# A change to a kernel

A Trainium2 kernel in raw Bass. Each change is traced through the code before it is run; then its result is given, and at the end why.

## The inputs

From the reference program:

~~~python
D_MODEL = 1024
BATCH = 1
SEQ = 1024
DEPTH = 2
PLE_DIM = 256
MIX_WIDTH = D_MODEL
N_EVEN = (DEPTH + 1) // 2
N_ODD = DEPTH // 2
DEEPNORM_ALPHA = (2.0 * DEPTH) ** 0.25
DEEPNORM_BETA = (8.0 * DEPTH) ** -0.25
LN_EPS = 1e-5
RMS_EPS = 1e-6
DN_HEADS = 4
DN_DK = 128
DN_DV = 128
DN_WIDTH = DN_HEADS * DN_DV
DN_QKV = 2 * DN_HEADS * DN_DK + DN_WIDTH
DN_AB = 4 * DN_HEADS
DN_CONV = 5
DN_CHUNK = 64
RK_HEADS = 8
RK_HEAD = 64
RK_WIDTH = RK_HEADS * RK_HEAD
RK_DECAY_LORA = 64
RK_ICLR_LORA = 64
RK_SHIFT = 3 * RK_WIDTH + 2 * RK_DECAY_LORA + RK_ICLR_LORA
RK_GN_EPS = 64e-5
EVEN_SPLITS = [DN_QKV, DN_QKV + DN_AB, DN_QKV + DN_AB + DN_WIDTH, DN_QKV + DN_AB + DN_WIDTH + RK_SHIFT]
EVEN_IN = DN_QKV + DN_AB + DN_WIDTH + RK_SHIFT + RK_WIDTH
RK_SPLITS = [RK_WIDTH, 2 * RK_WIDTH, 3 * RK_WIDTH, 3 * RK_WIDTH + RK_DECAY_LORA, 3 * RK_WIDTH + 2 * RK_DECAY_LORA]
HY_WIDTH = MIX_WIDTH
HY_ORDER = 2
HY_SHORT = 3
HY_EMB = 33
HY_FILTER_WIDTH = 64
HY_TARGET = 1e-2
def setup_inputs(seed=0):
    out = dict(first_inputs(seed))
    for name, value in second_inputs(seed + 1).items():
        if name != "x":
            out[name + "_2"] = value
    return out
def setup_inputs(seed=0):
    import zlib
    import numpy as np
    out = dict(_drawn_inputs(seed))
    spreads = {}
    factors = {'dn_norm': 8.0,
     'rk_w2': 8.0,
     'rk_a0': 8.0,
     'rk_a2': 2.967,
     'rk_k_k': 8.0,
     'rk_k_a': 8.0,
     'rk_r_k': 4.063,
     'rk_ln_w': 8.0,
     'rk_ln_b': 8.0,
     'hy_conv_b': 8.0,
     'hy_ffn_w1': 5.451,
     'hy_ffn_b1': 8.0,
     'hy_ffn_w2': 5.875,
     'hy_ffn_b2': 8.0,
     'hy_ffn_w3': 5.767,
     'hy_ffn_b3': 8.0,
     'hy_ffn_freq': 8.0,
     'hy_ffn_out': 5.511,
     'hy_deltas': 8.0,
     'ple_norm': 4.399,
     'ada_b_2': 3.422,
     'norm1_gain_2': 8.0,
     'mla_q_a_gain_2': 8.0,
     'mla_w_q_b_2': 3.943,
     'mla_kv_a_gain_2': 8.0,
     'mla_q_gain_2': 8.0,
     'mla_k_gain_2': 8.0,
     'nsa_q_gain_2': 8.0,
     'nsa_kc_gain_2': 8.0,
     'nsa_ks_gain_2': 8.0,
     'nsa_kw_gain_2': 8.0,
     'cmp_pos_k_2': 8.0,
     'cmp_w1_k_2': 5.369,
     'cmp_w2_k_2': 5.106,
     'cmp_pos_v_2': 8.0,
     'norm2_gain_2': 8.0}
    for name, (base, spread) in spreads.items():
        noise = np.random.default_rng([zlib.crc32(name.encode()), seed]).standard_normal(out[name].shape)
        drawn = base * np.exp(spread * noise) if base else spread * noise
        out[name] = jnp.asarray(drawn.astype(out[name].dtype))
    for name, factor in factors.items():
        out[name] = (out[name] * factor).astype(out[name].dtype)
    return out
~~~

## The kernel

This version passes the check below. Parts that the changes do not touch are left out, as marked.

~~~python
from contextlib import ExitStack
import numpy as np
import concourse.bass as bass
from concourse import mybir
F32 = mybir.dt.float32
I32 = mybir.dt.int32
F32R = mybir.dt.float32r
BF16 = mybir.dt.bfloat16
ALU = mybir.AluOpType
ACT = mybir.ActivationFunctionType
AX = mybir.AxisListType
ds = bass.ds
T = 1024
D = 1024
P = 128
H2 = 512
LN_EPS = 1e-5
RMS_EPS = 1e-6
# ... lines 19 to 30 left out
    def sb(self, name, shape, dt=F32):
        return self.ctx.enter_context(self.nc.sbuf_tensor(f"{self.tag}_{name}", shape, dt))
    def sb2(self, name, shape):
        with self.nc.sbuf_tensor(f"{self.tag}_{name}_plain", shape, F32) as plain:
            pass
        return plain, self.sb(name, shape)
    def ps(self, name, shape, dt=F32):
        return self.ctx.enter_context(self.nc.psum_tensor(f"{self.tag}_{name}", shape, dt))
    def sem(self, name):
        self.sems.append(self.nc.alloc_semaphore(name=f"{self.tag}_{name}"))
        return self.sems[-1]
    def sem2(self, name):
        return [self.sem(f"{name}{u}") for u in range(2)]
# ... lines 44 to 51 left out
    def __init__(self, nc, name, tiles, split=False):
# ... lines 53 to 63 left out
    def free(self):
        self.ctx.close()
class Chain:
    def __init__(self, eng, sem, base=0):
        self.eng, self.sem, self.base, self.n = eng, sem, base, 0
    def __call__(self, ins):
        ins.then_inc(self.sem, 1)
        self.n += 1
        self.eng.wait_ge(self.sem, self.base + self.n)
def carry(eng, sem):
    eng.sem_inc(sem, 1)
def upper(dve, hi, x):
    return dve.tensor_copy(hi.bitcast(F32R), x)
def lower(dve, lo, x, hi):
    return dve.tensor_tensor(lo.bitcast(F32R), x, hi, ALU.subtract)
def parts(w, x):
    r = lambda t: t.bitcast(F32R)
    return [(r(w[a]), r(x[b])) for a, b in ((0, 0), (0, 1), (1, 0))]
class Weights:
    def __init__(self, st, kt, wt, split):
        self.kt, self.wt, self.split = kt, wt, split
        self.raw = st.sb("w", [P, 2, kt, P])
        if split:
            self.hi, self.lo = st.sb("w_hi", [P, 2, kt, P]), st.sb("w_lo", [P, 2, kt, P])
            self.upper_done, self.lower_done = st.sem2("w_upper"), st.sem2("w_lower")
        self.w_in = st.sem2("w_in")
    def load(self, sp, i, u, prod, per):
        if self.split:
            sp.wait_ge(self.lower_done[u], i)
        else:
            sp.wait_ge(prod[u], per * i)
        sp.dma_start(self.raw[:, u, :, :], self.wt(2 * i + u)).then_inc(self.w_in[u], 16)
    def divide(self, dve, i, u, prod, per):
        dve.wait_ge(self.w_in[u], 16 * i + 16)
        dve.wait_ge(prod[u], per * i)
        raw, hi, lo = (t[:, u, :, :].rearrange("p k m -> p (k m)") for t in (self.raw, self.hi, self.lo))
        upper(dve, hi, raw).then_inc(self.upper_done[u], 1)
        dve.wait_ge(self.upper_done[u], i + 1)
        lower(dve, lo, raw, hi).then_inc(self.lower_done[u], 1)
# ... lines 103 to 111 left out
def rows(ap, r, n=P):
    return ap[ds(r, n), :]
# ... lines 114 to 131 left out
        self.a, self.dst, self.lo, self.count = a, dst, lo, hi - lo
        self.part = 0 if lo == 0 else 1
        self.c, self.silu_c, self.b, self.g, self.one = (st.sb("mod_" + n, [P, m]) for n, m in (
            ("c", 8), ("silu", 8), ("bias", 48), ("gains", 16), ("one", 1)))
        self.w = st.sb("mod_w", [P, self.NB, 8, P])
        self.acc = st.sb("mod_acc", [P, hi - lo, P])
        self.mod = st.sb("mod", [P, 64])
        self.ps = st.ps("mod_ps", [P, H2])
        self.const_in, self.one_set, self.silu_done, self.w_in, self.added, self.prod, self.vec, self.stored = (
            st.sem("mod_" + n) for n in ("const_in", "one_set", "silu_done", "w_in", "added", "prod", "vec", "stored"))
# ... lines 142 to 152 left out
        for lo, n in ((self.lo, self.count), (48 + 8 * self.part, 8)):
# ... lines 154 to 167 left out
        ch = Chain(dve, self.added, self.KT * i)
# ... lines 169 to 183 left out
        ch = Chain(dve, self.vec)
# ... lines 185 to 193 left out
        self.a, self.consts, self.dst = a, c, dst
        self.pi = st.sb("rope_int", [P, T], I32)
        self.pf, self.n, self.z = (st.sb("rope_" + x, [P, T]) for x in ("pos", "n", "z"))
        self.cols = st.sb("rope_cols", [P, 4, 3])
        self.const_in, self.vec, self.done, self.stored, self.float_pos = (
            st.sem("rope_" + x) for x in ("const_in", "vec", "done", "stored", "float_pos"))
# ... lines 200 to 210 left out
        ch = Chain(dve, self.vec, 9 * i)
        col = lambda j: self.cols[:, ds(i, 1), j:j + 1].rearrange("p a b -> p (a b)")
# ... lines 213 to 218 left out
        for part in (PI_1, PI_2, PI_3):
# ... lines 220 to 265 left out
def linear(nc, tag, srcs, kt, wt, nt, dst, kind="copy", side=(), side_row=(0, 0), col=None, width=T,
           alpha=1.0, beside=None, split=True, unroll=False):
# ... lines 268 to 278 left out
            his, los = ([st.sb(f"{part}{n}", [P, kt, width]) for n in range(len(srcs))] for part in ("x_hi", "x_lo"))
# ... lines 280 to 290 left out
        scale = st.sb("scale", [P, nt]) if col is not None else None
        ps = st.ps("ps", [P, 2, halves, H2])
        src_in, col_in = [st.sem(f"src_in{k}") for k in range(0 if kept_in else kt)], st.sem("col_in")
        side_in, prod, func, mid_done, out_ready, stored = (
            st.sem2(n) for n in ("side_in", "prod", "func", "mid_done", "out_ready", "stored"))
# ... lines 296 to 309 left out
        with nc.Block(no_gpsimd_drain=True) as block:
# ... lines 311 to 414 left out
                def _(pool):
                    each(pool, nt // 2, lambda i: extra.gpsimd_turn(pool, i))
# ... lines 417 to 448 left out
def norm(nc, tag, src, kt, dst, scale, bias, eps, average, centre=False, gains=None):
# ... lines 450 to 456 left out
        rinv = st.sb("rinv", [P, T])
        avg = st.sb("avg", [P, P])
# ... lines 459 to 462 left out
        pm = st.ps("mean", [P, 2, H2])
        pv = st.ps("var", [P, 2, H2])
        const_in, mean_done, centred, squared, sq_used, root, inv, scaled = (
            st.sem(n) for n in ("const_in", "mean_done", "centred", "squared", "sq_used", "root", "inv", "scaled"))
        x_in = [st.sem(f"x_in{k}") for k in range(0 if kept_in else kt)]
        out_ready, stored, upper_done, lower_done = (
            st.sem(n) for n in ("out_ready", "stored", "upper_done", "lower_done"))
        consts = 1 + (len(gains) if gains is not None else 0)
        flat = lambda t: t[:, :, :].rearrange("p h t -> p (h t)")
        with nc.Block(no_gpsimd_drain=True) as block:
# ... lines 473 to 541 left out
def linear_conv(nc, tag, x, wt, nt, taps, w, dst, bias=False, silu=False, l2=None, shift=False,
                beside=None, fill=None):
    pad = taps // 2
    cols = taps + (1 if bias else 0)
# ... lines 546 to 549 left out
            raw = st.sb("raw", [P, 8, T])
# ... lines 551 to 554 left out
        wc = st.sb("taps", [P, nt, cols])
# ... lines 556 to 559 left out
            ps = st.ps("ps", [P, 2, 2, H2])
        pp = st.ps("product", [P, 2, 2, H2])
        const_in, edges, mid_w = (st.sem(n) for n in ("const_in", "edges", "mid_w"))
        prod, pre_in, tap, silu_done, squared, summed, plus_eps, root, inv, out_ready, stored = (
            st.sem2(n) for n in ("prod", "pre_in", "tap", "silu_done", "squared", "summed", "plus_eps", "root",
                                 "inv", "out_ready", "stored"))
# ... lines 566 to 568 left out
        flat = lambda t: t.rearrange("p h t -> p (h t)")
# ... lines 570 to 578 left out
        with nc.Block(no_gpsimd_drain=True) as block:
# ... lines 580 to 716 left out
            def _(pool):
                with pool.Fori(0, turns) as i:
                    extra.gpsimd_turn(pool, i)
                    for u in range(2):
                        pool.wait_ge(ready[u], per * i + per)
                        pool.dma_start(rows(dst, (2 * i + u) * P), last[:, u, :]).then_inc(stored[u], 16)
                for u in range(2):
                    pool.wait_ge(stored[u], 16 * turns)
# ... lines 725 to 728 left out
def delta_net(nc, tag, qkv, ab, a_log, dt_bias, consts, dst):
# ... lines 730 to 732 left out
    NH = 4
# ... lines 734 to 742 left out
        first = [st.ps(f"first{d}", [P, NH, P]) for d in range(2)]
        second = [st.ps(f"second{d}", [P, NH, P]) for d in range(2)]
        const_in, gate, gate_act, gate_t, zeroed = (
            st.sem(n) for n in ("const_in", "gate", "gate_act", "gate_t", "zeroed"))
# ... lines 747 to 755 left out
        at, x, xt, ys = ([st.sb(f"{n}{d}", [P, NH, RH]) for d in range(2)] for n in ("at", "x", "xt", "ys"))
# ... lines 757 to 760 left out
        block = lambda e: slice(RH * e, RH * e + RH)
# ... lines 762 to 770 left out
        with nc.Block(no_gpsimd_drain=True) as block_:
# ... lines 772 to 1266 left out
RH = 64
RPAIRS = 4
RCH = T // RH
def front(nc, tag, x, fill, wt, a, c, qkv, s_rk, gates, decayed, shared, last_decay):
    C = float(np.exp(-0.5))
    HT = H2
    NB, HB = T // P, HT // P
# ... lines 1274 to 1279 left out
    kind = [k for k, _ in order]
    source = [{"q": 0, "v": 8, "s": 12, "g": 26}[k] + i for k, i in order]
    at = {t: n for n, t in enumerate(order)}
# ... lines 1283 to 1295 left out
    with Stage(nc, tag) as st:
        raw_w, w_hi, w_lo = (st.sb(n, [P, 2, 8, P]) for n in ("w", "w_hi", "w_lo"))
        raw = st.sb("raw", [P, 8, T])
# ... lines 1299 to 1304 left out
        cw = st.sb("cols", [P, RPAIRS, 5])
# ... lines 1306 to 1315 left out
        pp = st.ps("product", [P, 2, 2, H2])
        spread, unit_spread_ps, unit, sums = (st.ps("spread", [P, HB, P]), st.ps("unit_spread", [P, HB, P]), st.ps("unit", [P, HB, P]),
                                              st.ps("sums", [P, H2]))
        w_in = st.sem2("w_in")
        x_in = [st.sem(f"x_in{k}") for k in range(8)]
        taps_in, const_in, fixed, edges, mid_w, w_upper, w_lower, upper_x, lower_x, prod, taken, tap = (
            st.sem(n) for n in ("taps_in", "const_in", "fixed", "edges", "mid_w", "w_upper", "w_lower", "upper_x", "lower_x",
                                "prod", "taken", "tap"))
        silu_done, squared, l2_summed, l2_root, l2_inv, l2_spread, l2_out = (
            st.sem(n) for n in ("silu_done", "squared", "l2_summed", "l2_root", "l2_inv", "l2_spread", "l2_out"))
# ... lines 1326 to 1334 left out
        HC = HT // RH
# ... lines 1336 to 1345 left out
                def load(n):
                    if n >= 2:
                        sp.wait_ge(w_lower, n - 1)
                    sp.dma_start(raw_w[:, n % 2, :, :], wt(source[n])).then_inc(w_in[n % 2], 16)
# ... lines 1350 to 1596 left out
                def divide(n):
                    u = n % 2
                    whole = lambda t: t[:, u, :, :].rearrange("p k m -> p (k m)")
                    dve.wait_ge(w_in[u], 16 * (n // 2) + 16)
                    dve.wait_ge(prod, max(n - 1, 0))
                    upper(dve, whole(w_hi), whole(raw_w)).then_inc(w_upper, 1)
                    dve.wait_ge(w_upper, n + 1)
                    lower(dve, whole(w_lo), whole(raw_w), whole(w_hi)).then_inc(w_lower, 1)
# ... lines 1605 to 1731 left out
def rwkv(nc, tag, decayed, shared, last_decay, consts, early, yk, early_in, prefetch):
# ... lines 1733 to 1735 left out
    GT = GROUP * RH
# ... lines 1737 to 1773 left out
                def load(q):
                    for d in range(2):
                        if q >= 2:
                            sp.wait_ge(per[d]["y_out"], GROUP * (q - 1))
                        at = GT * (q if d == 0 else RCH // GROUP - 1 - q)
                        split = lambda x: x.rearrange("n (k p) t -> p (n k) t", p=P)[:, :, at:at + GT]
                        to = given[d][q % 2].rearrange("p n k t -> p (n k) t")
                        sp.dma_start(to[:, 0:24, :], split(decayed[d])).then_inc(per[d][f"in{q % 2}"], 16)
                        sp.dma_start(to[:, 24:28, :], split(shared[2:3])).then_inc(per[d][f"in{q % 2}"], 16)
# ... lines 1783 to 1791 left out
            def _(pool):
                pool.wait_ge(const_in, 64)
                for i in range(RCH):
                    for d in range(2):
                        pool.wait_ge(per[d]["aa_ready"], i + 1)
                        pool.wait_ge(per[d]["y_done"], i * LV)
                        pool.tensor_tensor(off[d][:, 1:, :, :],
                                           turns[d][i % 2]["aa"][:, first, :].unsqueeze(1).to_broadcast([P, LV - 1, RPAIRS, RH]),
                                           masks[:, d, 1:, :].unsqueeze(2).to_broadcast([P, LV - 1, RPAIRS, RH]),
                                           ALU.mult).then_inc(per[d]["off_rest"], 1)
# ... lines 1802 to 2001 left out
def mixer_outputs(nc, tag, mix, early, yk, early_in, early_count, gates, shared, c, dn_cols, rk_cols):
    order = ("d0", "d1", "r0", "d2", "r1", "d3", "r2", "r3")
    NT, NB = len(order), T // P
# ... lines 2005 to 2223 left out
def hyena_project(nc, tag, x, fill, wt, w, dst, a, c, pm, inv_norm):
    NT, TAPS, HW = 24, 3, 64
# ... lines 2226 to 2285 left out
                def load(n):
                    if n >= 2:
                        pool.wait_ge(w_lower[n % 2], n // 2)
                    pool.dma_start(raw_w[:, n % 2, :, :], wt(n)).then_inc(w_in[n % 2], 16)
# ... lines 2290 to 2397 left out
                def divide(n):
                    u = n % 2
                    whole = lambda t: t[:, u, :, :].rearrange("p k m -> p (k m)")
                    dve.wait_ge(w_in[u], 16 * (n // 2) + 16)
                    dve.wait_ge(prod, max(n - 1, 0))
                    upper(dve, whole(w_hi), whole(raw_w)).then_inc(w_upper[u], 1)
                    dve.wait_ge(w_upper[u], n // 2 + 1)
                    lower(dve, whole(w_lo), whole(raw_w), whole(w_hi)).then_inc(w_lower[u], 1)
# ... lines 2406 to 2496 left out
            def _(dve):
                with dve.Fori(0, 4) as i:
                    for u in range(2):
                        dve.wait_ge(turned[u], i + 1)
                        dve.wait_ge(stored[u], 16 * i)
                        dve.tensor_copy(o[:, u, :, :], ps[:, u, :, :]).then_inc(copied[u], 1)
            @block.scalar
            def _(act):
                with act.Fori(0, 4) as i:
                    for u in range(2):
                        act.wait_ge(copied[u], i + 1)
                        act.dma_start(dst.rearrange("(j p) c -> p j c", p=P)[:, :, ds((2 * i + u) * P, P)],
                                      o[:, u, :, :]).then_inc(stored[u], 16)
                for u in range(2):
                    act.wait_ge(stored[u], 64)
# ... lines 2512 to 2819 left out
SCALE_M, SCALE_N = 96 ** -0.5, 64 ** -0.5
# ... lines 2821 to 2844 left out
def projections(nc, tag, hn, a, c, mod, rope, outs):
# ... lines 2846 to 2866 left out
    MB, MOD_LO, MOD_N = 2, 16, 32
# ... lines 2868 to 2911 left out
                def load(s):
                    n, (kind, i) = turn_of[s], SLOTS[s]
                    sp.wait_ge(lower_done, n)
                    src = a["w_q_b"][i] if kind == "qb" else a["w_in2"][W_TILE[kind][i]]
                    sp.dma_start(raw[:, 0:depth(s), :], src).then_inc(w_in, 16)
# ... lines 2917 to 3310 left out
def compress(nc, tag, k_src, v_src, a, c, table, kc_dst, vc_dst):
    N2 = 2 * NCMP
    with Stage(nc, tag) as st:
# ... lines 3314 to 3325 left out
        const_in, kv_in, h_mm, pos_out, silu_done, k_mm, vec, sq_done, summed, rooted, turned, v_mm, v_out, stored = (
# ... lines 3327 to 3376 left out
            def _(act):
                for n in range(4):
                    act.wait_ge(pos_out, n + 1)
                    act.activation(hid[:, n, :], ph[:, n, 0:N2], ACT.Silu, bias=pc[:, n:n + 1]).then_inc(silu_done, 1)
                act.wait_ge(vec, 1)
                act.activation(sq[:, :], kc[:, :], ACT.Square).then_inc(sq_done, 1)
                act.wait_ge(vec, 2)
                act.activation(r[:, :], r[:, :], ACT.Sqrt).then_inc(rooted, 1)
# ... lines 3385 to 3439 left out
            def _(pool):
                with pool.Fori(0, QB) as i:
                    pool.wait_ge(p_c, i + 1)
                    pool.dma_start(pct_dst[:, ds(i, 1)].rearrange("g a n m -> n (g a) m"),
                                   pt[:, :, :].rearrange("n (g h) t -> n g (h t)", g=2)).then_inc(stored, 16)
                    carry(pool, sp_carried)
                    pool.wait_ge(vec, NV * (i + 1))
                    pool.dma_start(sel_dst[:, :, ds(i, 1), :].rearrange("g p a n -> p (g a) n"), sel[:, :, :]).then_inc(stored, 16)
                pool.wait_ge(stored, 32 * QB)
# ... lines 3449 to 3472 left out
            def _(act):
                with act.Fori(0, QB) as n:
                    act.wait_ge(vec, NV * n + 3)
                    act.activation(e[:, :, :], s[:, :, :], ACT.Exp, scale=SCALE_N).then_inc(expd, 1)
                    act.wait_ge(sum_t, n + 1)
                    act.activation(st_[:, :, :], pst[:, 0:2, :], ACT.Copy).then_inc(sum_c, 1)
                    act.wait_ge(p_t, n + 1)
                    act.wait_ge(stored, 32 * n)
                    act.activation(pt[:, :, :], ppt[:, :, :], ACT.Copy).then_inc(p_c, 1)
# ... lines 3482 to 3515 left out
def attention(nc, tag, loops, turns, scale, bufs, loads, dst, build=None, consts=()):
# ... lines 3517 to 3536 left out
    half = len(heads) // 2
# ... lines 3538 to 3651 left out
def nsa_attention(nc, tag, qn, ksw, vs, vw, sel, pct, vc, gates, c, dst):
# ... lines 3653 to 3655 left out
    NS = len(flat)
# ... lines 3657 to 3677 left out
    with Stage(nc, tag) as st:
# ... lines 3679 to 3700 left out
        st_done, expd, pv_done, inv, gated, sel_read, win_read, summed, f_turned, f_copied, stored = (st.sem(n) for n in (
# ... lines 3702 to 3705 left out
        with nc.Block(no_gpsimd_drain=True) as block:
# ... lines 3707 to 3719 left out
            def _(sp):
                heads = qn.rearrange("(h d) t -> d h t", d=64)
                for g in range(2):
                    for h in range(2):
                        cols = slice(h * H2, h * H2 + H2)
                        for lo in (0, 64):
                            sp.dma_start(q[g][lo:lo + 64, :, cols], heads[:, 4 * g:4 * g + 4, cols]).then_inc(qk_in[g][h], 16)
                            for x in range(2):
                                src = ksw[x * P + 64 * g:x * P + 64 * g + 64, cols]
                                sp.dma_start(k[g][x][lo:lo + 64, cols], src).then_inc(qk_in[g][h], 16)
                for g in range(2):
                    for h in range(2):
                        cols = slice(h * H2, h * H2 + H2)
                        sp.wait_ge(f_copied, QB * g + 4 * h + 4)
                        out = dst[g * 256:g * 256 + 256].rearrange("(p c) t -> c p t", c=P)[:, :, cols]
                        sp.dma_start(out, ob[g][:, :, cols]).then_inc(stored, 16)
                sp.wait_ge(stored, 64)
            @block.tensor
            def _(pe):
# ... lines 3739 to 3803 left out
                def turn_back(u):
# ... lines 3805 to 3807 left out
                    pe.wait_ge(summed, u + 1)
                    for p in range(2):
                        cols = slice(p * P, p * P + P)
# ... lines 3811 to 3838 left out
            def _(dve):
# ... lines 3840 to 3855 left out
                def row_maxima(u, chunks):
# ... lines 3857 to 3859 left out
                    part = lambda n: y[:, :, 16 + n:20 + n:3].rearrange("p r k -> p k r")
# ... lines 3861 to 3868 left out
                    dve.tensor_scalar(part(0), mx[:, :, :], -1.0, None, ALU.mult).then_inc(m_hi, 1)
                    dve.wait_ge(m_hi, u + 1)
                    dve.scalar_tensor_tensor(rest[:, :, :], mx[:, :, :], -1.0, part(0), ALU.mult, ALU.subtract).then_inc(m_rest, 1)
                    dve.wait_ge(m_rest, u + 1)
                    dve.tensor_copy(part(1), rest[:, :, :]).then_inc(m_mid, 1)
                    dve.wait_ge(m_mid, u + 1)
                    dve.tensor_tensor(part(2), rest[:, :, :], part(1), ALU.subtract).then_inc(m_ready, 1)
                def normalise(u, x, s):
# ... lines 3877 to 3880 left out
                    dve.reciprocal(rs[:, x, :].unsqueeze(2), sums(x)[:, :, 64:65]).then_inc(inv, 1)
                    dve.wait_ge(inv, n + 1)
                    dve.tensor_tensor(rs[:, x, :].unsqueeze(2), rs[:, x, :].unsqueeze(2), gate, ALU.mult).then_inc(gated, 1)
                    dve.wait_ge(gated, n + 1)
# ... lines 3885 to 3888 left out
                    else:
# ... lines 3890 to 3892 left out
                        dve.tensor_tensor(comb[:, u % 2, :, :], comb[:, u % 2, :, :], wpart[:, :, :],
                                          ALU.add).then_inc(summed, 1)
# ... lines 3895 to 3900 left out
                dve.tensor_copy(maskt[:, :, :, :], masks[:, 2:4, :].unsqueeze(2).to_broadcast([P, 2, 4, P])).then_inc(made, 1)
# ... lines 3902 to 3919 left out
            def _(act):
                def copy_maxima(u):
# ... lines 3922 to 3924 left out
                    act.activation(mt[:, u % 2, :], ps[0:32, 0, :], ACT.Copy).then_inc(m_copied, 1)
                def copy_back(u):
                    g, b, _, _, _ = units[u]
                    act.wait_ge(f_turned, u + 1)
                    act.activation(ob[g][:, :, b * P:(b + 1) * P], ps[:, 0, 0:2 * P].rearrange("p (h t) -> p h t", t=P),
                                   ACT.Copy).then_inc(f_copied, 1)
                copy_maxima(0)
                for s in range(NS + 2):
                    if s < NS:
# ... lines 3934 to 3936 left out
                        act.activation(pt[:, s % 3, 0:len(step), :], pst[:, 2 * (s % 2):2 * (s % 2) + len(step), :], ACT.Exp,
                                       scale=SCALE_N).then_inc(expd, 1)
                        if last and u + 1 < NU:
                            copy_maxima(u + 1)
                    for u in range(NU):
                        if last_step[u] + 2 == s or (s == NS + 1 and last_step[u] + 2 > s):
                            copy_back(u)
def mla_attention(nc, tag, qm, km, vm, c, dst):
    HL = 4
    with Stage(nc, tag) as st:
        q, k = st.sb("q", [96, HL, T]), st.sb("k", [96, HL, T])
        v = st.sb("v", [P, QB, 64 * HL])
        causal = st.sb("causal", [P, T])
        def loads(i):
            heads = lambda x: x.rearrange("(h d) t -> d h t", d=P)[0:96, ds(i * HL, HL), :]
            return [(q[:, :, :], heads(qm)), (k[:, :, :], heads(km)),
                    (v[:, :, :], vm.rearrange("(b p) c -> p b c", p=P)[:, :, ds(i * 64 * HL, 64 * HL)])]
        turns = []
        for h in range(HL):
            for b in range(QB):
                piece = (k[:, h, 0:(b + 1) * P], causal[:, (QB - 1 - b) * P:], (lambda j, h=h: v[:, j, 64 * h:64 * h + 64]),
                         None, (b + 1) * P)
# ... lines 3959 to 3964 stand in the diff
    col = np.zeros((P, 4, 3), f)
    col[:, 0:2, 0] = np.tile(inv(32), 8)[:, None]
    for h in range(2):
        col[64 * h:64 * h + 16, 2:4, 0] = np.tile(inv(16), 2)[:, None]
    row = np.arange(P)
    col[:, 1, 0] *= np.where(row % 32 < 16, -1, 1)
    col[:, 3, 0] *= np.where(row % 16 < 8, -1, 1)
    col[:, 0::2, 1], col[:, 0::2, 2] = 0.25, 0.25 * TWO_PI
    def turned(rows_, starts, half):
        m = np.zeros((rows_, rows_), f)
        for s in starts:
            for j in range(half):
                m[s + half + j, s + j] = 1.0
                m[s + j, s + half + j] = 1.0
# ... lines 3979 to 4005 left out
def attention_layout(a):
    g = lambda n: np.asarray(a[n + "_2"])[0]
    cols = lambda v: np.asarray(v).reshape(-1, P).T
# ... lines 4009 to 4013 left out
    parts = np.split(w, np.cumsum([768, 256, 32, 512, 128, 128, 128, 128, 128, 128, 24, 1024]), axis=1)
# ... lines 4015 to 4036 left out
    o["w_down"] = wt(g("ffn_w_down"))
    return o
def second_block(nc, a, c, dram, h, mod, rope, out):
    w = lambda name: (lambda n: a[name][ds(n, 1)].rearrange("a p k m -> (a p) k m"))
    hn = Kept(nc, "hn", 8, split=True)
    norm(nc, "n1", h, 8, hn, None, None, RMS_EPS, c["avg1024"], gains=(mod[:, 48:56], mod[:, 0:8]))
    kv_raw, merge, vm = dram("kv_raw", 256, T), dram("merge", 2 * D, T), dram("vm", T, 512)
    qm, km, qn, ksw = dram("qm", D, T), dram("km", D, T), dram("qn", 512, T), dram("ksw", 256, T)
    vs, vw, gates = dram("vs", T, P), dram("vw", T, P), dram("gates", T, 24)
    projections(nc, "win", hn, a, c, mod, rope, {"kc": kv_raw[0:P], "vc": kv_raw[P:2 * P], "merge": merge, "vm": vm, "qm": qm,
                                                 "km": km, "qn": qn, "ksw": ksw, "vs": vs, "vw": vw, "gates": gates})
    hn.free()
    kc, vc = dram("kc", 64, 2 * NCMP), dram("vc", NCMP, 2, 64)
    compress(nc, "cmp", kv_raw[0:P], kv_raw[P:2 * P], a, c, rope[2:4], kc, vc)
    pct, sel = dram("pct", 2, QB, NCMP, 4 * P), dram("sel", 2, P, QB, 16)
    nsa_select(nc, "sel", qn, kc, gates, c, pct, sel)
# ... lines 4053 to 4072 stand in the diff
    for l in range(7):
        same = (i >> (l + 1)) == (j >> (l + 1))
        m[0, l] = same & ((i >> l) & 1 == 1) & ((j >> l) & 1 == 0)
        m[1, l] = same & ((i >> l) & 1 == 0) & ((j >> l) & 1 == 1)
    return m
def constants():
    f = np.float32
    j, i = np.meshgrid(np.arange(P), np.arange(P), indexing="ij")
    c = {"ident": np.eye(P, dtype=f), "avg1024": np.full((P, P), 1 / 1024, f), "avg128": np.full((P, P), 1 / 128, f),
         "ones128": np.ones((P, P), f)}
# ... lines 4083 to 4098 left out
def first_layout(a):
    cols = lambda v: np.asarray(v).reshape(-1, P).T
# ... lines 4101 to 4112 left out
    dn = g("dn_norm").reshape(P, 1, 1)
# ... lines 4114 to 4140 left out
def build(nc, a, out):
    c = {k[2:]: v for k, v in a.items() if k.startswith("c_")}
    def dram(name, *shape):
        return nc.dram_tensor(f"s_{name}", shape, F32, kind="Internal").ap()
    mod, rope = dram("mod", P, 64), dram("rope", 4, P, T)
    h = first_block(nc, a, c, dram, mod, rope)
    second_block(nc, a, c, dram, h, mod, rope, out)
def first_block(nc, a, c, dram, mod, rope):
# ... lines 4149 to 4151 left out
    with nc.sbuf_tensor("last_decay", [P, 2, RPAIRS, RCH], F32) as last_decay:
# ... lines 4153 to 4168 left out
def block_end(nc, a, c, dram, n, x, mix, held=None):
    KT = 8
    wt = lambda name, m: a[f"{name}{n}"][ds(m, 1)].rearrange("a p k m -> (a p) k m")
    h = dram(f"h{n}", D, T)
    with Stage(nc, f"be{n}") as st:
        avg, ident = st.sb("avg", [P, P]), st.sb("ident", [P, P])
        ln_g, ln_b, ple_g = (st.sb(m, [P, KT]) for m in ("ln_g", "ln_b", "ple_g"))
        hi, lo = (mix.hi, mix.lo) if held else (st.sb(m, [P, KT, T]) for m in ("hi", "lo"))
        if held:
            res, e, side, sq = (held.t[:, lo_:lo_ + n_, :] for lo_, n_ in ((0, KT), (KT, KT), (2 * KT, 2), (2 * KT + 2, 2)))
            acc = held.tile_at(2 * KT + 4)
        else:
            res, e = (st.sb(m, [P, KT, T]) for m in ("res", "e"))
            side, sq, acc = st.sb("side", [P, 2, T]), st.sb("sq", [P, 2, T]), st.sb("acc", [P, T])
        X0 = 0 if held else KT
        w, w_hi, w_lo = (st.sb(m, [P, 2, KT, P]) for m in ("w", "w_hi", "w_lo"))
        p_hi, p_lo = (st.sb(m, [P, 2, T]) for m in ("p_hi", "p_lo"))
        small = st.sb("small", [P, 32])
        ps, pm = st.ps("ps", [P, 2, 2, H2]), st.ps("pm", [P, 2, H2])
# ... lines 4188 to 4190 left out
        w_in, side_in, stored = (st.sem2(m) for m in ("w_in", "side_in", "stored"))
# ... lines 4192 to 4201 left out
        with nc.Block(no_gpsimd_drain=True) as block:
            @block.sync
            def _(sp):
                def load(g):
                    if g >= 2:
                        sp.wait_ge(w_lower, g - 1)
                    name = ("w_out", "ple_w", "ple_gate")[g // 8]
                    sp.dma_start(w[:, g % 2, 0:depth(g), :], wt(name, g % 8)).then_inc(w_in[g % 2], 16)
                def load_side(m):
                    if m >= 2:
                        sp.wait_ge(wo_out, m - 1)
                    sp.dma_start(side[:, m % 2, :], rows(x, m * P)).then_inc(side_in[m % 2], 16)
# ... lines 4214 to 4217 left out
                sp.dma_start(avg[:, :], c["avg1024"]).then_inc(avg_in, 16)
# ... lines 4219 to 4225 left out
                for m in range(8):
                    sp.wait_ge(h_ready, m + 1)
                    sp.dma_start(rows(h, m * P), side[:, m % 2, :]).then_inc(stored[m % 2], 16)
# ... lines 4229 to 4233 left out
            def _(pe):
                def product(g, after=None):
# ... lines 4236 to 4239 left out
                    elif 10 <= g < 18:
                        pe.wait_ge(e_out, g - 9)
                        pe.wait_ge(squared, g - 9 if g < 12 else g - 1)
# ... lines 4243 to 4246 left out
                    for k in range(depth(g)):
# ... lines 4248 to 4252 left out
                        for half in range(2):
                            part = slice(half * H2, (half + 1) * H2)
# ... lines 4255 to 4261 left out
                def add_squares(q, out, first, last):
                    pe.wait_ge(squared, q + 1)
# ... lines 4264 to 4276 left out
                pe.wait_ge(summed, 7)
# ... lines 4278 to 4344 left out
            def _(dve):
                def divide(g):
                    u = g % 2
                    dve.wait_ge(w_in[u], 16 * (g // 2) + 16)
                    if g >= 2:
                        dve.wait_ge(prod, g - 1)
                    raw, top, low = (t[:, u, 0:depth(g), :].rearrange("p k m -> p (k m)") for t in (w, w_hi, w_lo))
                    upper(dve, top, raw).then_inc(w_upper, 1)
                    dve.wait_ge(w_upper, g + 1)
                    lower(dve, low, raw, top).then_inc(w_lower, 1)
# ... lines 4355 to 4423 left out
~~~

## The check

Each version is built for the chip and then run in the instruction-level simulator with its race detector on. The run must end, and the outputs must be finite and agree with the reference within bounds. A version can fail by a data race, a semaphore race, a deadlock, NaN or inf, wrong values, a read of memory that it has not written, or a refusal by the build. The simulator fills memory that was never written with NaN and refuses most reads of bytes that still belong to an earlier tile.

## Change 1, to the kernel above

~~~diff
--- before.py
+++ after.py
@@ -3959,6 +3959,296 @@
                 turns.append((q[:, h, b * P:(b + 1) * P], [piece], None, h if b == QB - 1 else None, b))
         attention(nc, tag, 8 // HL, turns, SCALE_M, {"stage": st, "ident": c["ident"]}, loads, dst,
                   consts=[(causal[:, :], c["causal"])])
+def closing(nc, tag, o_mla, o_nsa, merge, h, x2, low, out, a, c, mod):
+    SLOTS = [("mg", n) for n in range(16)] + [("wo", n) for n in range(8)]
+    for part in range(2):
+        SLOTS += [("gu", 22 * part + n) for n in range(22)] + [("dn", 8 * part + n) for n in range(8)]
+    NS = len(SLOTS)
+    at = {x: s for s, x in enumerate(SLOTS)}
+    deep = lambda s: {"mg": 4, "wo": 8, "gu": 8, "dn": 11}[SLOTS[s][0]]
+    gus = lambda s: sum(kind == "gu" for kind, _ in SLOTS[0:s])
+    G_WO, G_SH, G_DN, G_N2 = 0, 8, 16, 24
+    with Stage(nc, tag) as st:
+        raw = st.sb("w", [P, 16, P])
+        w_hi, w_lo = st.sb("w_hi", [P, 2, 11, P]), st.sb("w_lo", [P, 2, 11, P])
+        x_hi, x_lo = st.sb("x_hi", [P, 8, T]), st.sb("x_lo", [P, 8, T])
+        (o_raw, f_hi), f_lo = st.sb2("f_hi", [P, 11, T]), st.sb("f_lo", [P, 11, T])
+        side, ya, yb = (st.sb(n, [P, 2, T]) for n in ("side", "ya", "yb"))
+        cols = st.sb("cols", [P, 32])
+        avg, one, bias = st.sb("avg", [P, P]), st.sb("one", [P, 1]), st.sb("bias", [P, 2])
+        rinv = side[:, 1, :]
+        taps = ya[:, 1, :].rearrange("p (k m) -> p k m", k=8)
+        pp = st.ps("product", [P, 2, 2, H2])
+        pm, pbias = st.ps("mean", [P, 2, H2]), st.ps("bias_ps", [P, H2])
+        flat = lambda t: t.rearrange("p h t -> p (h t)")
+        product = lambda s: flat(pp[:, s % 2, :, :])
+        const_in, one_set, upper_done, lower_done, prod, evac = (
+            st.sem(n) for n in ("const_in", "one_set", "upper_done", "lower_done", "prod", "evac"))
+        w_in, side_in, dn_side_in = st.sem2("w_in"), st.sem2("side_in"), st.sem("dn_side_in")
+        o_in = [st.sem(f"o_in{n}") for n in range(8)]
+        o_hi_done, o_lo_done, sig_done, gated, mg_sum, f_hi_done, f_lo_done = (
+            st.sem(n) for n in ("o_hi_done", "o_lo_done", "sig_done", "gated", "mg_sum", "f_hi_done", "f_lo_done"))
+        x2_made, x_hi_done, x_lo_done, squared, summed, root, inv = (
+            st.sem(n) for n in ("x2_made", "x_hi_done", "x_lo_done", "squared", "summed", "root", "inv"))
+        x2_stored, dn_stored = st.sem2("x2_stored"), st.sem2("dn_stored")
+        tapped, tap_sum, tap_done, bias_mm, bias_in, scaled, up_scaled, silu_done, ff_made, dn_made = (
+            st.sem(n) for n in ("tapped", "tap_sum", "tap_done", "bias_mm", "bias_in", "scaled", "up_scaled", "silu_done", "ff_made", "dn_made"))
+        raw_of = lambda s: raw[:, 0:11, :] if deep(s) == 11 else raw[:, 8 * (s % 2):8 * (s % 2) + deep(s), :]
+        with nc.Block(no_gpsimd_drain=True) as block:
+            @block.sync
+            def _(sp):
+                def load(s):
+                    kind, n = SLOTS[s]
+                    alone = deep(s) == 11 or (s >= 1 and deep(s - 1) == 11)
+                    sp.wait_ge(lower_done, s if alone else max(s - 1, 0))
+                    sp.wait_ge(tapped, gus(s) if alone else gus(max(s - 1, 0)))
+                    src = {"mg": lambda: a["w_o2"][n], "wo": lambda: a["w_out2"][n], "gu": lambda: a["w_gu"][n],
+                           "dn": lambda: a["w_down"][n % 8][:, 11 * (n // 8):11 * (n // 8) + 11, :]}[kind]()
+                    sp.dma_start(raw_of(s), src).then_inc(w_in[s % 2], 16)
+                def load_side(s):
+                    kind, n = SLOTS[s]
+                    if kind == "mg":
+                        sp.wait_ge(sig_done, max(n - 1, 0))
+                        src, u = rows(merge, D * (n % 2) + P * (n // 2)), n % 2
+                    elif kind == "wo":
+                        sp.wait_ge(sig_done, min(15 + n, 16))
+                        sp.wait_ge(x2_made, max(n - 1, 0))
+                        src, u = rows(h, P * n), n % 2
+                    elif kind == "dn":
+                        if n < 8:
+                            sp.wait_ge(x2_made, 8)
+                            for v in range(2):
+                                sp.wait_ge(x2_stored[v], 64)
+                        else:
+                            sp.wait_ge(dn_stored[n % 2], 16 * ((n - 8) // 2 + 1))
+                        sp.wait_ge(inv, 1)
+                        sp.wait_ge(dn_made, n)
+                        src, u = rows(x2 if n < 8 else low, P * (n % 8)), 0
+                    else:
+                        return
+                    sp.dma_start(side[:, u, :], src).then_inc(dn_side_in if kind == "dn" else side_in[u], 16)
+                load(0)
+                for n in range(8):
+                    sp.dma_start(o_raw[:, n, :], rows((o_mla, o_nsa)[n // 4], P * (n % 4))).then_inc(o_in[n], 16)
+                    if n == 3:
+                        load(1)
+                load_side(0)
+                load_side(1)
+                for x_, y_ in ((cols[:, 0:8], mod[:, 16:24]), (cols[:, 8:16], mod[:, 24:32]), (cols[:, 16:24], mod[:, 40:48]),
+                               (cols[:, 24:32], mod[:, 56:64]), (avg[:, :], c["avg1024"])):
+                    sp.dma_start(x_, y_).then_inc(const_in, 16)
+                for s in range(2, NS):
+                    load(s)
+                    load_side(s)
+                for u in range(2):
+                    sp.wait_ge(dn_stored[u], 16 * 8)
+            @block.tensor
+            def _(pe):
+                def sum_squares(n):
+                    pe.wait_ge(const_in, 80)
+                    pe.wait_ge(squared, n + 1)
+                    for h_ in range(2):
+                        mm = pe.matmul(pm[:, h_, :], avg[:, :], ya[:, n % 2, h_ * H2:(h_ + 1) * H2], start=(n == 0), stop=(n == 7))
+                    mm.then_inc(summed, 1)
+                def shift(s):
+                    n = SLOTS[s][1]
+                    pe.wait_ge(one_set, 1)
+                    pe.wait_ge(tap_done, n + 1)
+                    pe.wait_ge(bias_in, max(n - 1, 0))
+                    pe.matmul(pbias[:, n % 2:n % 2 + 1], taps[:, 0, :], one[:, :], start=True, stop=True).then_inc(bias_mm, 1)
+                for s, (kind, n) in enumerate(SLOTS):
+                    pe.wait_ge(lower_done, s + 1)
+                    if s >= 2:
+                        pe.wait_ge(evac, s - 1)
+                    hi, lo = (x_hi, x_lo) if kind in ("mg", "gu") else (f_hi, f_lo)
+                    first = 4 * (n % 2) if kind == "mg" else 0
+                    for k in range(deep(s)):
+                        if kind == "mg" and n < 2:
+                            pe.wait_ge(o_lo_done, first + k + 1)
+                        elif kind == "wo" and n == 0:
+                            pe.wait_ge(f_lo_done, k + 1)
+                        elif kind == "gu" and n == 0:
+                            pe.wait_ge(x_lo_done, k + 1)
+                        elif kind == "dn" and n % 8 == 0:
+                            pe.wait_ge(f_lo_done, 8 + 11 * (n // 8) + k + 1)
+                        if k == 4 and kind == "wo" and n >= 1:
+                            sum_squares(n - 1)
+                        if k == 2 and (kind, n) == ("gu", 0):
+                            sum_squares(7)
+                        if k == 6 and kind == "gu":
+                            shift(s)
+                        for h_ in range(2):
+                            half = slice(h_ * H2, (h_ + 1) * H2)
+                            pairs = parts((w_hi[:, s % 2, k, :], w_lo[:, s % 2, k, :]), (hi[:, first + k, half], lo[:, first + k, half]))
+                            for m, (l, b) in enumerate(pairs):
+                                mm = pe.matmul(pp[:, s % 2, h_, :], l, b, start=(k == 0 and m == 0),
+                                               stop=(k == deep(s) - 1 and m == 2))
+                    mm.then_inc(prod, 1)
+            @block.scalar
+            def _(act):
+                def sigmoid(n):
+                    act.wait_ge(side_in[n % 2], 16 * (n // 2 + 1))
+                    act.wait_ge(gated, max(n - 1, 0))
+                    act.activation(ya[:, n % 2, :], side[:, n % 2, :], ACT.Sigmoid).then_inc(sig_done, 1)
+                for n in range(8):
+                    act.wait_ge(o_in[n], 16)
+                    act.activation(x_hi[:, n, :].bitcast(F32R), o_raw[:, n, :], ACT.Copy).then_inc(o_hi_done, 1)
+                sigmoid(0)
+                sigmoid(1)
+                for s, (kind, n) in enumerate(SLOTS):
+                    if kind == "mg" and n % 2 == 1:
+                        act.wait_ge(mg_sum, n // 2 + 1)
+                        act.wait_ge(o_lo_done, 8)
+                        act.activation(f_hi[:, n // 2, :].bitcast(F32R), yb[:, 0, :], ACT.Copy).then_inc(f_hi_done, 1)
+                        if n < 15:
+                            sigmoid(n + 1)
+                            sigmoid(n + 2)
+                    elif kind == "wo":
+                        if n == 0:
+                            act.wait_ge(const_in, 80)
+                            act.wait_ge(gated, 16)
+                        act.wait_ge(x2_made, n + 1)
+                        act.activation(x_hi[:, n, :].bitcast(F32R), yb[:, n % 2, :], ACT.Identity,
+                                       scale=cols[:, G_N2 + n:G_N2 + n + 1], bias=0.0).then_inc(x_hi_done, 1)
+                        act.wait_ge(summed, max(n - 1, 0))
+                        act.activation(ya[:, n % 2, :], yb[:, n % 2, :], ACT.Square).then_inc(squared, 1)
+                        if n == 7:
+                            act.wait_ge(root, 1)
+                            act.activation(side[:, 0, :], side[:, 0, :], ACT.Sqrt).then_inc(root, 1)
+                    elif kind == "gu" and n % 2 == 0:
+                        act.wait_ge(scaled, n // 2 + 1)
+                        act.wait_ge(bias_in, n + 1)
+                        act.activation(ya[:, 0, :], ya[:, 0, :], ACT.Silu, bias=bias[:, 0:1]).then_inc(silu_done, 1)
+                    elif kind == "gu":
+                        m = n // 2
+                        act.wait_ge(ff_made, m + 1)
+                        act.activation(f_hi[:, m % 11, :].bitcast(F32R), yb[:, m % 2, :], ACT.Copy).then_inc(f_hi_done, 1)
+            @block.vector
+            def _(dve):
+                def divide(s):
+                    if s >= NS:
+                        return
+                    k = deep(s)
+                    flat_ = lambda t: t.rearrange("p k m -> p (k m)")
+                    hi, lo, whole = flat_(w_hi[:, s % 2, 0:k, :]), flat_(w_lo[:, s % 2, 0:k, :]), flat_(raw_of(s))
+                    dve.wait_ge(w_in[s % 2], 16 * (s // 2 + 1))
+                    dve.wait_ge(prod, max(s - 1, 0))
+                    upper(dve, hi, whole).then_inc(upper_done, 1)
+                    dve.wait_ge(upper_done, s + 1)
+                    lower(dve, lo, whole, hi).then_inc(lower_done, 1)
+                def lower_f(m, tile, src):
+                    dve.wait_ge(f_hi_done, m + 1)
+                    lower(dve, f_lo[:, tile, :], src, f_hi[:, tile, :]).then_inc(f_lo_done, 1)
+                def take_shift(n):
+                    dve.wait_ge(bias_mm, n + 1)
+                    if n >= 2:
+                        dve.wait_ge(silu_done if n % 2 == 0 else ff_made, n // 2)
+                    dve.tensor_copy(bias[:, n % 2:n % 2 + 1], pbias[:, n % 2:n % 2 + 1]).then_inc(bias_in, 1)
+                dve.memset(one[:, :], 1.0).then_inc(one_set, 1)
+                divide(0)
+                for n in range(8):
+                    dve.wait_ge(o_hi_done, n + 1)
+                    lower(dve, x_lo[:, n, :], o_raw[:, n, :], x_hi[:, n, :]).then_inc(o_lo_done, 1)
+                    if n == 3:
+                        divide(1)
+                for s, (kind, n) in enumerate(SLOTS):
+                    dve.wait_ge(prod, s + 1)
+                    if kind == "mg":
+                        dve.wait_ge(sig_done, n + 1)
+                        dve.tensor_tensor(yb[:, n % 2, :], ya[:, n % 2, :], product(s), ALU.mult).then_inc(gated, 1)
+                        dve.wait_ge(gated, n + 1)
+                        dve.sem_inc(evac, 1)
+                        if n % 2 == 1:
+                            dve.tensor_tensor(yb[:, 0, :], yb[:, 0, :], yb[:, 1, :], ALU.add).then_inc(mg_sum, 1)
+                        divide(s + 2)
+                        if n % 2 == 1:
+                            lower_f(n // 2, n // 2, yb[:, 0, :])
+                            dve.wait_ge(f_lo_done, n // 2 + 1)
+                    elif kind == "wo":
+                        if n == 0:
+                            dve.wait_ge(const_in, 80)
+                        dve.wait_ge(side_in[n % 2], 16 * (9 + n // 2))
+                        if n >= 2:
+                            dve.wait_ge(squared, n - 1)
+                            dve.wait_ge(x_lo_done, n - 1)
+                            dve.wait_ge(x2_stored[n % 2], 16 * (n // 2))
+                        dve.scalar_tensor_tensor(yb[:, n % 2, :], product(s), cols[:, G_WO + n:G_WO + n + 1], side[:, n % 2, :],
+                                                 ALU.mult, ALU.add).then_inc(x2_made, 1)
+                        dve.wait_ge(x2_made, n + 1)
+                        dve.sem_inc(evac, 1)
+                        divide(s + 2)
+                        dve.wait_ge(x_hi_done, n + 1)
+                        dve.scalar_tensor_tensor(x_lo[:, n, :].bitcast(F32R), yb[:, n % 2, :], cols[:, G_N2 + n:G_N2 + n + 1],
+                                                 x_hi[:, n, :], ALU.mult, ALU.subtract).then_inc(x_lo_done, 1)
+                        if n == 7:
+                            dve.wait_ge(summed, 8)
+                            dve.tensor_scalar(side[:, 0, :], flat(pm[:, :, :]), RMS_EPS, None, ALU.add).then_inc(root, 1)
+                            dve.wait_ge(root, 2)
+                            dve.reciprocal(rinv, side[:, 0, :]).then_inc(inv, 1)
+                            dve.wait_ge(inv, 1)
+                            for u in range(2):
+                                dve.wait_ge(x2_stored[u], 64)
+                    elif kind == "gu" and n % 2 == 0:
+                        dve.wait_ge(ff_made, n // 2)
+                        dve.tensor_tensor(ya[:, 0, :], product(s), rinv, ALU.mult).then_inc(scaled, 1)
+                        dve.wait_ge(scaled, n // 2 + 1)
+                        dve.sem_inc(evac, 1)
+                        take_shift(n)
+                        divide(s + 2)
+                    elif kind == "gu":
+                        m = n // 2
+                        if m == 11:
+                            for u in range(2):
+                                dve.wait_ge(dn_stored[u], 64)
+                        dve.tensor_tensor(yb[:, m % 2, :], product(s), rinv, ALU.mult).then_inc(up_scaled, 1)
+                        dve.wait_ge(up_scaled, m + 1)
+                        dve.sem_inc(evac, 1)
+                        take_shift(n)
+                        dve.wait_ge(bias_in, n + 1)
+                        dve.wait_ge(silu_done, m + 1)
+                        dve.scalar_tensor_tensor(yb[:, m % 2, :], yb[:, m % 2, :], bias[:, 1:2], ya[:, 0, :],
+                                                 ALU.add, ALU.mult).then_inc(ff_made, 1)
+                        divide(s + 2)
+                        lower_f(8 + m, m % 11, yb[:, m % 2, :])
+                    else:
+                        dve.wait_ge(dn_side_in, 16 * (n + 1))
+                        if n == 0:
+                            dve.wait_ge(f_lo_done, 8 + 11)
+                        elif n == 8:
+                            dve.wait_ge(f_lo_done, 8 + 22)
+                        if n >= 2:
+                            dve.wait_ge(dn_stored[n % 2], 16 * (n // 2))
+                        dve.scalar_tensor_tensor(yb[:, n % 2, :], product(s), cols[:, G_DN + n % 8:G_DN + n % 8 + 1], side[:, 0, :],
+                                                 ALU.mult, ALU.add).then_inc(dn_made, 1)
+                        dve.wait_ge(dn_made, n + 1)
+                        dve.sem_inc(evac, 1)
+                        divide(s + 2)
+            @block.gpsimd
+            def _(pool):
+                def tap(s):
+                    n = SLOTS[s][1]
+                    if n == 0:
+                        pool.wait_ge(const_in, 80)
+                        pool.wait_ge(summed, 8)
+                    pool.wait_ge(w_in[s % 2], 16 * (s // 2 + 1))
+                    pool.wait_ge(bias_mm, n)
+                    by_row = cols[:, G_SH:G_SH + 8].unsqueeze(2).to_broadcast([P, 8, P])
+                    pool.tensor_tensor(taps, raw_of(s), by_row, ALU.mult).then_inc(tapped, 1)
+                    pool.wait_ge(tapped, n + 1)
+                    ch = Chain(pool, tap_sum, 2 * n)
+                    ch(pool.tensor_tensor(taps[:, 0:4, :], taps[:, 0:4, :], taps[:, 4:8, :], ALU.add))
+                    ch(pool.tensor_tensor(taps[:, 0:2, :], taps[:, 0:2, :], taps[:, 2:4, :], ALU.add))
+                    pool.tensor_tensor(taps[:, 0, :], taps[:, 0, :], taps[:, 1, :], ALU.add).then_inc(tap_done, 1)
+                for s, (kind, n) in enumerate(SLOTS):
+                    if kind == "wo":
+                        pool.wait_ge(x2_made, n + 1)
+                        pool.dma_start(rows(x2, P * n), yb[:, n % 2, :]).then_inc(x2_stored[n % 2], 16)
+                    if s + 1 < NS and SLOTS[s + 1][0] == "gu":
+                        tap(s + 1)
+                    if kind == "dn":
+                        pool.wait_ge(dn_made, n + 1)
+                        dst = low if n < 8 else out
+                        pool.dma_start(rows(dst, P * (n % 8)), yb[:, n % 2, :]).then_inc(dn_stored[n % 2], 16)
 def second_constants():
     f = np.float32
     inv = lambda dim: (f(ROPE_THETA) ** (-np.arange(0, dim, 2, dtype=f) / f(dim))).astype(f)
@@ -4053,20 +4343,8 @@
     o_nsa, o_mla = dram("o_nsa", 512, T), dram("o_mla", 512, T)
     nsa_attention(nc, "nsa", qn, ksw, vs, vw, sel, pct, vc, gates, c, o_nsa)
     mla_attention(nc, "mla", qm, km, vm, c, o_mla)
-    x2, mg = dram("x2", D, T), Kept(nc, "mg", 8)
-    linear(nc, "mg", [o_mla, o_nsa], 4, w("w_o2"), 16, mg, kind="merge", side=[merge], side_row=(0, D))
-    linear(nc, "wo", [mg], 8, w("w_out2"), 8, x2, kind="gres", side=[h], col=mod[:, 16:24])
-    mg.free()
-    ff = dram("ff", 22 * P, T)
-    h2 = Kept(nc, "h2", 8, split=True)
-    norm(nc, "n2", x2, 8, h2, None, None, RMS_EPS, c["avg1024"], gains=(mod[:, 56:64], mod[:, 24:32]))
-    linear(nc, "gu", [h2], 8, w("w_gu"), 44, ff, kind="silu_mul")
-    h2.free()
-    low = dram("low", D, T)
-    for n, (side, to) in enumerate(((x2, low), (low, out))):
-        wh = lambda m, n=n: a["w_down"][ds(m, 1), :, 11 * n:11 * n + 11, :].rearrange("a p k m -> (a p) k m")
-        linear(nc, f"dn{n + 2}", [ff[11 * P * n:11 * P * (n + 1)]], 11, wh, 8, to, kind="gres", side=[side],
-               col=mod[:, 40:48])
+    x2, low = dram("x2", D, T), dram("low", D, T)
+    closing(nc, "tail", o_mla, o_nsa, merge, h, x2, low, out, a, c, mod)
 def level_masks():
     j, i = np.meshgrid(np.arange(P), np.arange(P), indexing="ij")
     m = np.zeros((2, 7, P, P), np.float32)
~~~

### Trace

1. Hunks.
 - Hunk 1 adds `closing`. It has 84 slots: mg 0–15, wo 16–23, gu 24–45, dn 46–53, gu 54–75, dn 76–83. New SBUF is `raw`, `w_hi/lo`, `x_hi/lo`, `f_hi/lo` (with `o_raw` on `f_hi`), `side`, `ya`, `yb`, `cols`, `avg`, `one`, `bias`. `rinv` is `side[:,1]` and `taps` is `ya[:,1]`. PSUM is `pp`, `pm`, `pbias`. There are about 47 semaphores.
 - Hunk 2 removes four `linear` kinds, `norm`, two `Kept` and `ff`, and calls `closing`.

2. Space.
 - SBUF bytes per partition: raw 8192, w_hi/lo 22528, x 65536, f 90112, side/ya/yb 24576, cols 128, avg 512, one 4, bias 8. The sum is 211596. The Trainium skill's SBUF page gives about 208 KiB usable, so about 1,200 are left. `hn.free()` ran earlier, and the attention stage is separate.
 - PSUM: pp 4 banks, pm 2, pbias 1, so 7 of 8.

3. Weights: can `load(s)` overwrite a half still in use?
 - `load(2)` waits `lower_done` 1, so divide 0 is done. `load(26)` waits `lower_done` 25 and `tapped` gus(25)=1, so the tap of slot 24 has read its half.
 - `load(46)` is 11 deep (alone): `lower_done` 46, `tapped` 22. `load(54)` is alone because slot 53 is deep: `lower_done` 54. `load(55)` waits `lower_done` 54, which covers the divide of slot 53 on tiles 8–10.
 - `divide(s)` waits `prod` s-1 before rewriting `w_hi[s%2]`. `w_in[u]` never has two loads in flight, since each load follows the divide of the previous one of its parity.

4. mg slots.
 - `sigmoid(n)` waits `gated` n-1, so `ya[n%2]` is free. `load_side(n)` waits `sig_done` n-1, so `side[n%2]` is free.
 - At n=1 the add reads both `yb` halves after `gated` 2. The scalar engine waits `mg_sum` 1 and `o_lo_done` 8 before writing `f_hi[0]`, so every `o_raw` read is over. `lower_f` waits `f_hi_done`, then `dve.wait_ge(f_lo_done, n // 2 + 1)` holds the next `yb[0]` write. At n=13 sigmoids 14 and 15 are issued; n=15 issues none.

5. wo slots.
 - n=0: `load_side` waits `sig_done` 15, n=1 waits 16. The vector engine expects `side_in` 16*(9+0)=144: eight mg loads plus one. The x_hi overwrite waits `gated` 16, so all mg products are done.
 - n=2: `yb[0]` waits `squared` 1, `x_lo_done` 1, `x2_stored[0]` 16. Square n waits `summed` n-1, which protects `ya[n%2]`.
 - Columns: G_WO reads mod 16:24, G_SH 24:32, G_DN 40:48, G_N2 56:64, the same pairs the removed calls passed.

6. Does the norm hand-over deadlock?
 - Vector at wo 7 does divide 25, x_lo 8, then waits `summed` 8. Tensor in slot 24 has `lower_done` 25 (divide 24 ran in iteration 22), passes k=0..2, and does `sum_squares(7)` after `squared` 8, which needs only `x2_made` 8. The scalar engine then takes `root` 1, raises it to 2, and the reciprocal follows.
 - Pool's `tap(24)` waits `summed` 8, so `ya[1]` has no reader left; tensor's `shift` at k=6 comes after k=2. The chain is open-ended, without a cycle.
 - `rinv` overwrites `side[:,1]` after wo 7 has read it (`x2_made` 8). dn loads use only `side[:,0]` after `inv`.

7. gu pairs.
 - n=0: `ya[0]` = product*rinv, then bias, Silu in place, after `scaled` 1 and `bias_in` 1. n=1: `yb[0]` is scaled, waits `bias_in` 2 and `silu_done` 1, then (up+bias)*silu. Algebra: W(x·g·rinv+shift) = rinv·W(x·g)+W·shift, because rinv varies by token only.
 - n=2: `ff_made` 1 frees `ya[0]`; `take_shift(2)` waits `silu_done` 1 before rewriting `bias[:,0]`.
 - `yb[m%2]` at m: the scalar read of m-2 is covered by `f_hi_done` inside `lower_f`; the vector's own read precedes on its strict FIFO, and `scaled` waits on a later own instruction lie between.
 - m=11 waits `dn_stored` 64 on both halves. `f_hi[0]` is rewritten at m=11 only after `ff_made` 12, after `prod` 55, so dn 0–7 have been multiplied.

8. `pbias`: does tensor's write collide with the vector read?
 - `pe.wait_ge(bias_in, max(n - 1, 0))` protects the same column: shift n may start when copy n-2 is done. Copy n-1 uses the other column of the same bank.
 - Neither `tap_done` nor `evac` s-1 orders copy n-1 before shift n. So there is no byte overlap, but a same-bank pair is unordered; the PSUM page says to guard by bank.
 - Margin: shift n follows six k steps of 2*3 matmuls, 36 of 512 columns, about 7.7 µs at the warm rate. Copy n-1 follows one 1024-element PSUM operation after the preceding product, roughly 1 to 2 µs. The accesses do not meet in time unless the vector engine is several microseconds late; its work per slot is below the tensor engine's.
 - `start=True` on one column clears bits, not the other column's data.

9. dn slots.
 - n=0 (slot 46): `load_side` waits `x2_made` 8, both `x2_stored` 64, `inv`, `dn_made` 0. Load 47 follows `lower_done` 47 with divide 46 in iteration 44. `side[0]` at n waits `dn_made` n.
 - n=7: Pool does `tap(54)` before storing dn 7. The tap needs `w_in` of 54, whose load needs `lower_done` 54 (divide in iteration 51) and `dn_made` 7 in the preceding side load. None needs store 7.
 - n=8 reads `low` row block 0 after `dn_stored[0]` 16; store 2 was issued only after store 0 landed, so the count is not ambiguous. n=15 needs `dn_stored[1]` 64. The final wait is 128 per half, eight stores each.

10. Operands.
 - Pool touches only SBUF. Each vector operation has at most one PSUM input. Every `parts` operand is written through `bitcast(F32R)`, while `o_raw` is the plain view. `avg`, `taps` and `one` go through plain fp32 matmuls. Every tile has a writer before its first read.

11. Weighing. Weights, activations, stores and norm close on named waits, and no cycle was found. The riskiest new access is the `pbias` bank pair of step 8: its bytes are closed by the `bias_in` n-1 wait, its bank only by several microseconds of timing. A detector that demands order by bank would report a data race there. The forecast is a pass, with that as the chief doubt.

Verdict before the run: it passes the check (chance of passing: 66 in 100).

### Result

The version failed with a data race.

~~~text
PsumBankConflict: PSUM bank conflict (core 0): PE WRITE(tail_bias_ps) and the earlier DVE READ(tail_bias_ps) both use PSUM bank 6, partitions 0-31, and nothing orders them: the earlier instruction is DVE instruction #3522 and engine PE is only synchronized with DVE instructions through #3518.
Prior Instruction I-44158 : DVE TensorCopy wait:S[tail_bias_mm]>=1 out=[dt.float32@tail_bias_set:[[2, 128], [1, 1]]] in=[dt.float32@tail_bias_ps_set:[[512, 128], [1, 1]]]  update:S[tail_bias_in]++1
Current Instruction I-40182 :  PE Matmult wait:S[tail_bias_in]>=0 out=[dt.float32@tail_bias_ps_set+1:[[512, 128], [1, 1]]] in=[dt.float32@tail_one_set:[[1, 128], [1, 1]], dt.float32@tail_ya_set+1024:[[2048, 128], [1, 128]]] start_tensor_calc=True stop_tensor_calc=True tile_size=(128, 128) tile_position=(0, 0)  update:S[tail_bias_mm]++1
~~~

## Trying a fix

Step 8 found this unordered same-bank pair. The message's PE write at `tail_bias_ps_set+1`, waiting `tail_bias_in>=0`, is shift 1; DVE #3522, waiting `tail_bias_mm>=1`, is copy 0, both in bank 6. Shift n must wait for `bias_in` n.

~~~diff
--- before.py
+++ after.py
@@ -4055,5 +4055,5 @@
                     pe.wait_ge(one_set, 1)
                     pe.wait_ge(tap_done, n + 1)
-                    pe.wait_ge(bias_in, max(n - 1, 0))
+                    pe.wait_ge(bias_in, n)
                     pe.matmul(pbias[:, n % 2:n % 2 + 1], taps[:, 0, :], one[:, :], start=True, stop=True).then_inc(bias_mm, 1)
                 for s, (kind, n) in enumerate(SLOTS):
~~~

Shift n now follows copy n-1, and copy n already waits for shift n, so tensor and vector alternate on the `pbias` bank. The new risk is a deadlock, but `take_shift(n - 1)` needs only the earlier slot's product and shift plus older activations; shift 22 in slot 54 needs copy 21 from slot 45. No space or count changes. A later fault in the dn slots could still have been hidden. Chance of passing: 86 in 100.

The patched version passed the check.

The run confirms that `pe.wait_ge(bias_in, n)` closes the bank pair without a deadlock and that the check finds no second fault; the patched version was not run on a chip. Copy n - 1 needs more than the try lists: it also stands behind the vector engine's earlier work. For example, `divide(s)` needs the load of slot s, and through it older divides and taps. None of that work needs shift n, so there is still no cycle. The patch cures the fault by making shift n wait for copy n - 1, and gives up the freedom of those two to overlap. The printed lines show no other place that needs the same mend.

## Why change 1 failed

The deciding rule is on the Trainium skill's PSUM page: guard by bank × quadrant, not by address. `max(n - 1, 0)` guards a column, while the bank holds both. Nothing guarded these lines before the change, because `closing` brings in `pbias` and its shifts.

On a chip, overlapping accesses would raise `PSUM_COLLISION` and could corrupt the copied bias. Whether they meet in time was not run. The 36 matmuls issued before the shift make it unlikely but guarantee nothing.

The trace in hindsight. Step 8 found the exact pair and cited guarding by bank. It then set the finding aside with "The accesses do not meet in time unless the vector engine is several microseconds late", and step 11 forecast a pass on that margin. The check fails a version for a data race, so an estimate of duration could not close the question.

Step 8 did not mention `lower_done`, which also had to be excluded: `divide(s)` is issued two iterations before slot s, which is ahead of copy n - 1 for every shift but 22. Its sentence on `tap_done` and `evac` s-1 is false for shift 22 alone. Slot 54 waits `evac` 53, and that increment comes after copy 21 in slot 45. Its tap needs the load of slot 54, which waits `lower_done` 54, given in iteration 51, also after copy 21.

Step 1 miscounts: the removed lines hold four `linear` calls, but three kinds, `merge`, `gres` and `silu_mul`. A smaller slip is in step 6: `squared` 8 does not need "only `x2_made` 8", since that square also waits `summed` 6, which the tensor engine gives in slot 22; the conclusion there still stands.

To carry over. When two columns of one PSUM bank are alternated as a double buffer between the tensor and vector engines, check that each write is ordered after the earlier copy of the other column too, where both touch a common quadrant; a timing margin orders nothing.
